# A change to a kernel

A Trainium2 kernel in raw Bass. Each change is traced through the code before it is run; then its result is given, and at the end why.

## The inputs

From the reference program:

~~~python
D_MODEL = 1024
BATCH = 1
SEQ = 2048
DEPTH = 1
N_MIXERS = 3
NORM_EPS = 1e-6
NEG_INF = -1e30
RWKV_HEAD_DIM = 64
RWKV_HEADS = D_MODEL // RWKV_HEAD_DIM
DECAY_LORA = 64
ICLR_LORA = 64
VALUE_LORA = 32
GATE_LORA = 128
RWKV_GN_EPS = 64e-5
N_RWKV_LAYERS = len(range(0, DEPTH, N_MIXERS))
N_VRES = N_RWKV_LAYERS - 1
NSA_HEADS = 16
NSA_KV_GROUPS = 2
NSA_HEAD_DIM = D_MODEL // NSA_HEADS
CMP_BLOCK = 32
CMP_STRIDE = 16
CMP_HIDDEN = 256
SLC_BLOCK = 64
SLC_TOPK = 16
WINDOW = 512
Q_BLOCK = 128
FORCE_BONUS = 1e4
NSA_IN_DIM = NSA_HEADS * NSA_HEAD_DIM + 6 * NSA_KV_GROUPS * NSA_HEAD_DIM + 3 * NSA_HEADS
N_NSA_LAYERS = len(range(1, DEPTH, N_MIXERS))
GLA_HEADS = 4
GLA_KEY_DIM = D_MODEL // 2
GLA_VAL_DIM = D_MODEL
GLA_GATE_LORA = 16
GLA_TAU = 16.0
GLA_CHUNK = 64
GLA_NORM_EPS = 1e-5
GLA_IN_DIM = 2 * GLA_KEY_DIM + 2 * GLA_VAL_DIM + GLA_GATE_LORA
N_GLA_LAYERS = len(range(2, DEPTH, N_MIXERS))
D_FF = 2816
FFN_CONV = 3
~~~

The reference program's inputs, by name, type and shape:

~~~text
x: float32 [1, 2048, 1024]
norm_g: float32 [1, 4, 1024]
ffn_w_in: float32 [1, 1024, 5632]
ffn_conv_w: float32 [1, 3, 2816]
ffn_conv_b: float32 [1, 2816]
ffn_w_out: float32 [1, 2816, 1024]
rwkv_mu: float32 [1, 6, 1024]
rwkv_w_rkv: float32 [1, 3, 1024, 1024]
rwkv_w0: float32 [1, 1024]
rwkv_w1: float32 [1, 1024, 64]
rwkv_w2: float32 [1, 64, 1024]
rwkv_a0: float32 [1, 1024]
rwkv_a1: float32 [1, 1024, 64]
rwkv_a2: float32 [1, 64, 1024]
rwkv_g1: float32 [1, 1024, 128]
rwkv_g2: float32 [1, 128, 1024]
rwkv_k_k: float32 [1, 1024]
rwkv_k_a: float32 [1, 1024]
rwkv_r_k: float32 [1, 16, 64]
rwkv_ln_w: float32 [1, 1024]
rwkv_ln_b: float32 [1, 1024]
rwkv_w_o: float32 [1, 1024, 1024]
rwkv_v0: float32 [0, 1024]
rwkv_v1: float32 [0, 1024, 32]
rwkv_v2: float32 [0, 32, 1024]
nsa_w_in: float32 [0, 1024, 1840]
nsa_cmp_w1: float32 [0, 2, 2048, 256]
nsa_cmp_b1: float32 [0, 2, 256]
nsa_cmp_w2: float32 [0, 2, 256, 64]
nsa_cmp_pe: float32 [0, 2, 32, 64]
nsa_w_o: float32 [0, 1024, 1024]
gla_w_in: float32 [0, 1024, 3088]
gla_a_up: float32 [0, 16, 512]
gla_a_bias: float32 [0, 512]
gla_norm_w: float32 [0, 256]
gla_w_o: float32 [0, 1024, 1024]
~~~

## The kernel

This version passes the check below. Parts that the changes do not touch are left out, as marked.

~~~python
import concourse.bass as bass
from concourse import mybir
from contextlib import ExitStack
import numpy as np
f32 = mybir.dt.float32
f16 = mybir.dt.float16
bf16 = mybir.dt.bfloat16
u32 = mybir.dt.uint32
f32r = mybir.dt.float32r
ALU = mybir.AluOpType
ACT = mybir.ActivationFunctionType
P = 128
D = 1024
S = 2048
KC = D // P
# ... lines 16 to 20 left out
FC = F // P
NORM_EPS = 1e-6
GN_EPS = 64e-5
CREDIT = 64
# ... lines 25 to 31 left out
def constants(nc, ctx, a):
# ... lines 33 to 40 left out
    with ExitStack() as c:
        rows = c.enter_context(nc.sbuf_tensor("vec_rows", [P, P], f32))
        pv = c.enter_context(nc.psum_tensor("pv", [P, P], f32))
        sem = lambda n: c.enter_context(nc.semaphore(n))
        rows_loaded, built, transposed, copied = sem("rows_loaded"), sem("built"), sem("transposed"), sem("copied")
        with nc.Block() as block:
# ... lines 47 to 77 left out
            def _(dve):
# ... lines 79 to 83 left out
                nc.vector.tensor_scalar(k.one_less_ka[:, :], k.vec[:, K_A:K_A + KC], -1.0, 1.0,
                                        ALU.mult, ALU.add).then_inc(copied, 1)
                dve.wait_ge(copied, 4)
    return k
def project(nc, k, a, scratch):
    T = 256
    NT = S // T
    TB = T // P
    assert TB == T // C
    x_rows = a["x"][0, :, :].rearrange("(n p) d -> n p d", p=P)
    with ExitStack() as c:
        sb = lambda n, s, d=f32: c.enter_context(nc.sbuf_tensor(n, s, d))
        ps = lambda n: c.enter_context(nc.psum_tensor(n, [P, 512], f32))
        sem = lambda n: nc.alloc_semaphore(name=n)
# ... lines 98 to 118 left out
        def csem(n):
            credited.append(sem(n))
            return credited[-1]
# ... lines 122 to 139 left out
        with nc.Block() as block:
            @block.gpsimd
            def _(pool):
                for s in credited:
                    pool.sem_inc(s, CREDIT)
        with nc.Block() as block:
            @block.sync
            def _(sp):
# ... lines 148 to 157 left out
                def load_x(tt):
                    sp.wait_ge(xt_ready, CREDIT + 2 * TB * tt)
                    sp.dma_start(xb[:, :, :], x_rows[bass.ts(tt, TB), :, :].rearrange("n p d -> p n d"))\
                      .then_inc(x_loaded, 16)
                def store_rows(tt):
                    for p in range(KC):
                        sp.wait_ge(rows_ready, CREDIT + KC * tt + p + 1)
                        sp.dma_start(scratch[bass.ts(tt, TB), p, :, :].rearrange("c q r -> q c r"),
# ... lines 166 to 185 left out
            def _(act):
# ... lines 187 to 195 left out
                def tile(tt, last):
                    def take_k(p):
# ... lines 198 to 200 left out
                        nc.scalar.activation(kT[:, p, :], pP[p % 2][:, 0:T], ACT.Copy).then_inc(proj_taken, 1)
# ... lines 202 to 206 left out
                        nc.scalar.activation(sq[:, :], kT[:, p, :], ACT.Square,
                                             scale=k.vec[:, K_K + p:K_K + p + 1]).then_inc(sq_ready, 1)
# ... lines 209 to 213 left out
                    nc.scalar.activation(hid_a[:, :], pX[1][0:LA, 0:T], ACT.Copy).then_inc(hid_taken, 1)
                    act.wait_ge(hid_ready, CREDIT + 3 * tt + 3)
                    nc.scalar.activation(hid_g[:, :], pH[:, 0:T], ACT.Tanh, scale=0.5).then_inc(hid_taken, 1)
                    act.wait_ge(ss_taken, CREDIT + KC * (tt + 1))
                    nc.scalar.activation(rnorm[:, :, :], rnorm[:, :, :], ACT.Sqrt).then_inc(norm_root, 1)
                    for p in range(KC):
# ... lines 220 to 223 left out
                        nc.scalar.activation(tw[:, :], pZ[:, 0:T], ACT.Tanh, bias=k.w0_half[:, p:p + 1],
                                             scale=0.5).then_inc(zw_taken, 1)
                        act.wait_ge(rk_ready, CREDIT + n)
                        nc.scalar.activation(ta[:, :], pZ[:, T:2 * T], ACT.Tanh, bias=k.a0_half[:, p:p + 1],
                                             scale=0.5).then_inc(za_taken, 1)
                        act.wait_ge(proj_ready, CREDIT + 3 * KC * tt + KC + 2 * p + 1)
                        act.wait_ge(bonus_ready, CREDIT + n)
                        nc.scalar.activation(rS[:, :], pP[0][:, 0:T], ACT.Copy).then_inc(proj_taken, 1)
# ... lines 232 to 234 left out
                        nc.scalar.activation(gS[:, :], pG[:, 0:T], ACT.Copy).then_inc(gate_taken, 1)
                        act.wait_ge(proj_ready, CREDIT + 3 * KC * tt + KC + 2 * p + 2)
                        nc.scalar.activation(rows[:, :, SV:SV + C], pP[1][:, 0:T].rearrange("q (c t) -> q c t", t=C),
                                             ACT.Copy).then_inc(proj_taken, 1)
                        act.wait_ge(cm_ready, CREDIT + n + 1)
                        nc.scalar.activation(e_in[:, :], cm[:, :], ACT.Exp).then_inc(exp_ready, 1)
                        nc.scalar.activation(e_out[:, :], cm[:, :], ACT.Exp, scale=-1.0).then_inc(exp_ready, 1)
# ... lines 242 to 255 left out
            def _(dve):
                V = nc.vector
                dve.wait_ge(set_up, 4)
                def norm_x(tt):
                    dve.wait_ge(x_squared, CREDIT + TB * (tt + 1))
                    V.tensor_scalar(xsq[:, :], xsq[:, :], 1.0 / D, NORM_EPS, ALU.mult, ALU.add).then_inc(mean_ready, 1)
# ... lines 262 to 280 left out
                def blend(tt, n, m):
# ... lines 282 to 288 left out
                    for q in range(KC):
                        last = V.scalar_tensor_tensor(
                            out=mix[n % 2][:, q, :], in0=xx[:, q, :],
                            scalar=k.vec[:, MU + m * KC + q:MU + m * KC + q + 1],
                            in1=yT[:, q, 1:T + 1], op0=ALU.mult, op1=ALU.add)
                    last.then_inc(mix_ready, 1)
                def tile(tt, last):
# ... lines 296 to 304 left out
                    V.tensor_scalar(hid_g[:, :], hid_g[:, :], 0.5, 0.5, ALU.mult, ALU.add).then_inc(hid_g_ready, 1)
                    blend(tt, 5, 3)
                    dve.wait_ge(norm_root, CREDIT + tt + 1)
                    for p in range(KC):
# ... lines 309 to 314 left out
                        V.tensor_scalar(lw[:, :], tw[:, :], -0.5 * DECAY, -0.5 * DECAY, ALU.mult, ALU.add)\
# ... lines 316 to 318 left out
                        V.tensor_tensor_scan(cum[:, :], not_first[:, :], lw[:, :], 0.0, ALU.mult, ALU.add)\
# ... lines 320 to 331 left out
                        V.tensor_scalar(ta[:, :], ta[:, :], 0.5, 0.5, ALU.mult, ALU.add).then_inc(rate_ready, 1)
                        dve.wait_ge(rate_ready, CREDIT + n + 1)
                        V.tensor_scalar(kn[:, :], ta[:, :], k.vec[:, K_A + p:K_A + p + 1], k.one_less_ka[:, p:p + 1],
                                        ALU.mult, ALU.add).then_inc(kn_ready, 1)
# ... lines 336 to 358 left out
                        V.scalar_tensor_tensor(out=rows[:, :, SBV:SBV + C], in0=by_chunk(cx),
                                               scalar=k.vec[:, LN_B + p:LN_B + p + 1], in1=by_chunk(gS),
                                               op0=ALU.add, op1=ALU.mult).then_inc(rows_ready, 1)
# ... lines 362 to 450 left out
def recur(nc, k, scratch, gated):
# ... lines 452 to 458 left out
    with ExitStack() as c:
        sb = lambda n, s, d=f32: c.enter_context(nc.sbuf_tensor(n, s, d))
        sem = lambda n: nc.alloc_semaphore(name=n)
# ... lines 462 to 478 left out
        scale = sb("scale", [P, KC, 1])
# ... lines 480 to 505 left out
        def csem(n):
            credited.append(sem(n))
            return credited[-1]
# ... lines 509 to 535 left out
        held = sem("held")
# ... lines 537 to 540 left out
        with nc.Block() as block:
            @block.gpsimd
            def _(pool):
                for s in credited:
                    pool.sem_inc(s, CREDIT)
        with nc.Block() as block:
            @block.gpsimd
            def _(pool):
# ... lines 549 to 552 left out
                for t in att_b + att_k + arx + zt + z + y + [scale]:
# ... lines 554 to 581 left out
                def finish(i, slot):
                    for q in range(Q):
# ... lines 584 to 592 left out
                        G.tensor_tensor(yg[q][:, :, :], yg[q][:, :, :], rows[slot][:, pairs, SBV:SBV + C], ALU.add)\
                         .then_inc(yg_ready, 1)
                with pool.Fori(0, NI // 2) as j:
                    for u in range(2):
# ... lines 597 to 599 left out
                        pool.sem_inc(held, 1)
# ... lines 601 to 613 left out
                        for q in range(Q):
                            wait_taken(pool, q, i, "mv")
                            pool.sem_inc(held, 1)
# ... lines 617 to 621 left out
            def _(sp):
                def store(i):
                    for q in range(Q):
                        sp.wait_ge(yg_ready, CREDIT + Q * i + q + 1)
                        sp.dma_start(gated[bass.ds(i, 1), q * QP:(q + 1) * QP, :, :].rearrange("o p q r -> q (o p) r"),
                                     yg[q][:, :, :]).then_inc(yg_stored, 16)
                sp.wait_ge(masks, set_up["n"])
                with sp.Fori(0, NI // 2) as j:
                    for u in range(2):
                        i = 2 * j + u
                        sp.wait_ge(yg_ready, CREDIT + Q * i)
                        sp.dma_start(rows[u][:, :, :], scratch[bass.ds(i, 1), :, :, :].rearrange("o p q r -> q (o p) r"))\
# ... lines 634 to 638 left out
            def _(act):
                def copy(q, i, name, out, in_, scale=1.0, last=True):
                    wait_filled(act, q, i, name)
                    ins = nc.scalar.activation(out, in_, ACT.Copy, scale=scale)
                    if last:
                        ins.then_inc(took["act"][q], 1)
                def center(i):
                    for q in range(Q):
# ... lines 647 to 649 left out
                        nc.scalar.activation(yc[q][:, :, :], got, ACT.Copy)
                        nc.scalar.activation(yn[q][:, :, :], got, ACT.Square).then_inc(took["act"][q], 1)
                def deviation(i):
                    for q in range(Q):
                        wait_filled(act, q, i, "var")
                        nc.scalar.activation(yn[q][:, :, :], bank_of(q, "var")[:, 0:QP * C]
                                             .rearrange("p (a t) -> p a t", t=C), ACT.Sqrt,
                                             bias=eps[:, :], scale=1.0 / HD).then_inc(took["act"][q], 1)
                act.wait_ge(masks, set_up["n"])
                with act.Fori(0, NI // 2) as j:
                    for u in range(2):
# ... lines 661 to 673 left out
                        for q in range(Q):
                            wait_taken(act, q, i, "b1")
                            nc.scalar.activation(lT16[q][:, :, :].rearrange("p (a h) t -> p a h t", h=2),
                                                 att_b[q][:, :, :, 0:C], ACT.Copy).then_inc(lT_ready[q], 1)
# ... lines 678 to 680 left out
                        for m in LEVELS:
                            for q in range(Q):
                                copy(q, i, f"u{m}", u16[q][:, :, :],
                                     bank_of(q, f"u{m}")[:, :].rearrange("p (h t) -> p h t", t=C), scale=-1.0)
# ... lines 685 to 695 left out
            def _(dve):
# ... lines 697 to 702 left out
                def grow(q, m, table, mask, b, part):
                    dve.sem_inc(held, 1)
# ... lines 705 to 713 left out
                V.scalar_tensor_tensor(out=centre[:, :], in0=k.ones_head[:, :], scalar=-1.0 / HD, in1=k.ident[:, :],
                                       op0=ALU.mult, op1=ALU.add).then_inc(masks, 1)
                with dve.Fori(0, NI // 2) as j:
                    for u in range(2):
                        i = 2 * j + u
                        for name, dst, p in (("b0", att_b, 0), ("k0", att_k, 0), ("b1", att_b, 1), ("k1", att_k, 1)):
                            for q in range(Q):
# ... lines 721 to 723 left out
                                dve.sem_inc(held, 1)
# ... lines 725 to 742 left out
                        for n in range(2):
# ... lines 744 to 747 left out
                            for q in range(Q):
# ... lines 749 to 753 left out
                                V.tensor_tensor(flat(sol[q]), flat(sol[q]), bank_of(q, f"d{n}")[:, :], ALU.add)\
# ... lines 755 to 757 left out
                        V.tensor_tensor(scale[:, :, :], scale[:, :, :], rows[u][:, :, SM:SM + 1], ALU.mult)\
                         .then_inc(scale_ready, 1)
                        dve.wait_ge(scale_ready, CREDIT + 2 * i + 1)
                        for q in range(Q):
                            wait_taken(dve, q, i - 1, "zn")
                            wait_filled(dve, q, i, "d1")
                            for p in range(QP):
                                V.scalar_tensor_tensor(
                                    out=z[q][:, p, :], in0=zt[q][:, p, :], scalar=scale[:, q * QP + p, :],
# ... lines 767 to 769 left out
                        V.tensor_copy(scale[:, :, :], rows[u][:, :, SE:SE + 1]).then_inc(scale_ready, 1)
# ... lines 771 to 776 left out
                        for q in range(Q):
                            wait_filled(dve, q, i, "zn")
                            V.tensor_tensor(zt[q][:, :, :], z[q][:, :, :],
                                            bank_of(q, "zn")[:, 0:QP * P].rearrange("p (a d) -> p a d", a=QP),
                                            ALU.add).then_inc(took["dve"][q], 1)
# ... lines 782 to 918 left out
def attend_out(nc, k, a, gated, h_dram, y2_dram):
# ... lines 920 to 925 left out
    with ExitStack() as c:
        sb = lambda n, s, d=f32: c.enter_context(nc.sbuf_tensor(n, s, d))
        ps = lambda n: c.enter_context(nc.psum_tensor(n, [P, 512], f32))
        sem = lambda n: nc.alloc_semaphore(name=n)
# ... lines 930 to 937 left out
        rs = [sb(f"rs{s}", [P, 1]) for s in range(2)]
# ... lines 939 to 943 left out
        y2 = [sb(f"y2_{s}", [P, 2, KC, P], f32r) for s in range(2)]
# ... lines 945 to 948 left out
        def csem(n):
            credited.append(sem(n))
            return credited[-1]
# ... lines 952 to 954 left out
        rs_ready = csem("rs_ready"); scaled = csem("scaled"); h_ready = csem("h_ready"); squared2 = csem("squared2")
# ... lines 956 to 960 left out
        with nc.Block() as block:
            @block.gpsimd
            def _(pool):
                for s in credited:
                    pool.sem_inc(s, CREDIT)
# ... lines 966 to 971 left out
        with nc.Block() as block:
            @block.sync
            def _(sp):
                def load_g(n, s):
                    sp.dma_start(g_raw[s][:, :, :], gated[bass.ds(n + 1, 1), :, :, :].rearrange("o p q r -> q (o p) r"))\
                      .then_inc(g_loaded[s], 16)
                def load_x(n, s):
                    sp.dma_start(xr[s][:, :], x_rows[bass.ds(n, 1), :, :].rearrange("o p d -> p (o d)"))\
                      .then_inc(xr_loaded[s], 16)
                def step(n, s, first=False, load=True):
# ... lines 982 to 984 left out
                    if not first:
                        sp.wait_ge(y2_lo, CREDIT + n)
                        sp.dma_start(y2_dram[:, :, :, bass.ds((n - 1) * P, P)], y2[1 - s][:, :, :, :].bitcast(f32))\
                          .then_inc(y2_stored[1 - s], 16)
                    sp.wait_ge(h_ready, CREDIT + 2 * (n + 1))
                    sp.dma_start(h_dram[bass.ds(n, 1), :, :].rearrange("o p d -> p (o d)"), h[s][:, :])\
# ... lines 991 to 1008 left out
                sp.dma_start(y2_dram[:, :, :, (NB - 1) * P:NB * P], y2[1][:, :, :, :].bitcast(f32)).then_inc(y2_stored[1], 16)
# ... lines 1010 to 1013 left out
            def _(pool):
                nc.gpsimd.memset(eps[:, :], NORM_EPS).then_inc(eps_set, 1)
                with pool.Fori(0, NB // 2) as j:
                    for s in range(2):
                        pool.wait_ge(y2_hi, CREDIT + 2 * j + s + 1)
                        nc.gpsimd.tensor_tensor(y2[s][:, LO, :, :], y2_raw[:, :, :], y2[s][:, HI, :, :].bitcast(f32),
                                                ALU.subtract).then_inc(y2_lo, 1)
            @block.tensor
            def _(pe):
# ... lines 1023 to 1030 left out
                def step(n, s, first=False, last=False):
                    pe.wait_ge(g_lo, CREDIT + n + 1)
                    pe.wait_ge(scaled, CREDIT + 2 * (n - 1))
# ... lines 1034 to 1055 left out
            def _(act):
                def high(n, s):
                    act.wait_ge(g_loaded[s], CREDIT + 8 * (n + 2 - s))
                    act.wait_ge(o_made, CREDIT + 2 * (n - 1))
                    nc.scalar.activation(g[s][:, HI, :, :], g_raw[s][:, :, :], ACT.Copy).then_inc(g_hi, 1)
                def high_y2(n, s):
                    act.wait_ge(y2_made, CREDIT + 2 * (n + 1))
                    act.wait_ge(y2_stored[s], CREDIT + 8 * (n - s))
                    nc.scalar.activation(y2[s][:, HI, :, :], y2_raw[:, :, :], ACT.Copy).then_inc(y2_hi, 1)
                def step(n, s, first=False, last=False):
# ... lines 1066 to 1074 left out
                    act.wait_ge(scaled, CREDIT + 2 * (n - 1))
                    nc.scalar.activation(rs[s][:, :], ss[s][:, 0:1], ACT.Sqrt, bias=eps[:, :], scale=1.0 / D)\
# ... lines 1077 to 1082 left out
                    nc.scalar.activation(rs2[s][:, :], ss2[s][:, :], ACT.Sqrt, bias=eps[:, :], scale=1.0 / D)\
# ... lines 1084 to 1088 left out
                for q in range(KC):
                    act.wait_ge(w_loaded[q], 16)
                    nc.scalar.activation(w[:, HI, q, :], w_raw[:, q, :], ACT.Copy).then_inc(w_hi, 1)
# ... lines 1092 to 1094 left out
            def _(dve):
# ... lines 1096 to 1100 left out
                def take_y2(n, s):
                    dve.wait_ge(y2_lo, CREDIT + n)
                    for i in range(2):
                        dve.wait_ge(t_made, CREDIT + 2 * n + i + 1)
                        V.tensor_tensor(y2_raw[:, 4 * i:4 * i + 4, :], pT[s][i][:, :].rearrange("p (c t) -> p c t", t=P),
                                        k.vec[:, G2 + 4 * i:G2 + 4 * i + 4].unsqueeze(2).to_broadcast([P, 4, P]),
                                        ALU.mult).then_inc(y2_made, 1)
                def step(n, s, first=False, last=False):
                    if not last:
                        low(n + 1, 1 - s)
                    dve.wait_ge(squared, CREDIT + 2 * (n + 1))
                    V.tensor_tensor(ss[s][:, 0:1], ss[s][:, 0:1], ss[s][:, 1:2], ALU.add).then_inc(mean1, 1)
                    dve.wait_ge(root1, CREDIT + n + 1)
                    V.reciprocal(rs[s][:, :], rs[s][:, :]).then_inc(rs_ready, 1)
                    dve.wait_ge(rs_ready, CREDIT + n + 1)
                    dve.wait_ge(h_stored[s], CREDIT + 8 * (n - s))
                    for half in range(HALVES):
                        cols = slice(half * 512, (half + 1) * 512)
                        V.scalar_tensor_tensor(out=h[s][:, cols], in0=pO[s][half][:, :], scalar=rs[s][:, :],
                                               in1=post_g[:, cols], op0=ALU.mult, op1=ALU.mult).then_inc(scaled, 1)
                    dve.wait_ge(xr_loaded[s], CREDIT + 8 * (n + 2 - s))
                    for half in range(HALVES):
                        cols = slice(half * 512, (half + 1) * 512)
                        dve.wait_ge(scaled, CREDIT + 2 * n + half + 1)
                        V.tensor_tensor(h[s][:, cols], h[s][:, cols], xr[s][:, cols], ALU.add).then_inc(h_ready, 1)
                    if not first:
                        take_y2(n - 1, 1 - s)
                    dve.wait_ge(root2, CREDIT + n + 1)
                    V.reciprocal(rs2[s][:, :], rs2[s][:, :]).then_inc(rs2_ready, 1)
                    dve.wait_ge(rs2_ready, CREDIT + n + 1)
                    dve.wait_ge(t_made, CREDIT + 2 * (n - 1))
                    V.tensor_scalar(hn[s][:, :], h[s][:, :], rs2[s][:, :], None, ALU.mult).then_inc(hn_ready, 1)
                low(0, 0)
                for q in range(KC):
                    dve.wait_ge(w_hi, q + 1)
                    V.tensor_tensor(w[:, LO, q, :], w_raw[:, q, :], w[:, HI, q, :].bitcast(f32), ALU.subtract)\
                     .then_inc(w_lo, 1)
                dve.wait_ge(post_loaded, 16)
                steps(dve, step)
                take_y2(NB - 1, 1)
def ffn(nc, k, a, h_dram, y2_dram, out):
    T = 512
    NT = S // T
    TB = T // P
    HALVES = D // 512
    ITEMS = 2 * FC
    HI, LO = 0, 1
    PASSES = ((HI, HI), (HI, LO), (LO, HI))
    w_in = a["ffn_w_in"][0, :, :].rearrange("(c p) f -> p c f", p=P)
    w_out = a["ffn_w_out"][0, :, :].rearrange("(c p) f -> c p f", p=P)
    out_rows = out[0, :, :].rearrange("(n p) d -> n p d", p=P)
    with ExitStack() as c:
        sb = lambda n, s, d=f32: c.enter_context(nc.sbuf_tensor(n, s, d))
        sem = lambda n: nc.alloc_semaphore(name=n)
        post_g = sb("post_g3", [P, D])
        y2 = sb("y2_split", [P, 2, KC, T], f32r)
        w_raw = [sb(f"w_raw{s}", [P, 2, KC * P]) for s in range(2)]
        w = [sb(f"w_split{s}", [P, 2, 2, KC * P], f32r) for s in range(2)]
        acts = sb("acts", [P, FC, T])
        act = [sb(f"act_split{s}", [P, 2, T], f32r) for s in range(2)]
        halo = sb("halo", [P, FC, 2])
        gate = [sb(f"gate{s}", [P, T + 2]) for s in range(2)]
        conv = [sb(f"conv{s}", [P, T]) for s in range(2)]
        conv_rows = sb("conv_rows", [4 * FC, P])
        conv_vec = sb("conv_vec", [P, 4, FC])
        o_sb = sb("o_sb", [P, TB, D])
        hb = sb("hb", [P, TB, D])
        squares = [sb(f"squares_f{s}", [P, 512]) for s in range(2)]
        ss = sb("ss_f", [P, TB, HALVES]); ss_sum = sb("ss_sum", [P, TB]); rs = sb("rs_f", [P, TB]); eps = sb("eps_f", [P, 1])
        po = [[c.enter_context(nc.psum_tensor(f"po{b}_{h}", [P, 512], f32)) for h in range(HALVES)] for b in range(TB)]
        pg, pu = [po[s][0] for s in range(2)], [po[s][1] for s in range(2)]
        credited = []
        def csem(n):
            credited.append(sem(n))
            return credited[-1]
        w_out_loaded = [csem(f"w_out_loaded{s}") for s in range(2)]; w_in_loaded = [csem(f"w_in_loaded{s}") for s in range(2)]
        y2_loaded = sem("y2_loaded"); hb_loaded = sem("hb_loaded"); stored = sem("out_stored")
        hi_made = csem("w_hi_made"); lo_made = csem("w_lo_made"); item_done = csem("item_done")
        act_hi_made = csem("act_hi_made"); act_lo_made = csem("act_lo_made")
        gate_made = csem("gate_made"); gate_copied = csem("gate_copied"); halo_in = csem("halo_in")
# ... lines 1181 to 1187 stand in the diff
            @block.gpsimd
            def _(pool):
                for s in credited:
                    pool.sem_inc(s, CREDIT)
        with nc.Block() as block:
            @block.sync
            def _(sp):
                def load_in(m, f, s, slot_sem=None):
                    sp.wait_ge(lo_made, CREDIT + m - 1)
                    sp.dma_start(w_raw[s][:, 0, :].rearrange("p (c f) -> p c f", f=P), w_in[:, :, bass.ts(f, P)])\
                      .then_inc(w_in_loaded[s], 16)
                    sp.dma_start(w_raw[s][:, 1, :].rearrange("p (c f) -> p c f", f=P), w_in[:, :, bass.ds(f * P + F, P)])\
                      .then_inc(w_in_loaded[s], 16)
                sp.dma_start(conv_rows[0:3 * FC, :], a["ffn_conv_w"][0, :, :].rearrange("w (c p) -> (w c) p", p=P))\
                  .then_inc(conv_loaded, 16)
                sp.dma_start(conv_rows[3 * FC:4 * FC, :], a["ffn_conv_b"][0, :].rearrange("(c p) -> c p", p=P))\
                  .then_inc(conv_loaded, 16)
                with sp.Fori(0, NT) as tt:
                    m0 = ITEMS * tt
                    with sp.Fori(0, FC // 2) as g:
                        for s in range(2):
                            load_in(m0 + 2 * g + s, 2 * g + s, s)
                    with sp.Fori(0, FC // 2) as g:
                        for s in range(2):
                            f = 2 * g + s
                            sp.wait_ge(lo_made, CREDIT + m0 + FC + f - 1)
                            sp.dma_start(w_raw[s][:, 0, :], w_out[bass.ds(f, 1), :, :].rearrange("o p d -> p (o d)"))\
                              .then_inc(w_out_loaded[s], 16)
                load_in(ITEMS * NT, 0, 0)
            @block.gpsimd
# ... lines 1218 to 1234 stand in the diff
                            .then_inc(stored, 16)
                pool.dma_start(hb[:, :, :], h_dram[0:TB, :, :].rearrange("n p d -> p n d")).then_inc(hb_loaded, 16)
                with pool.Fori(0, NT - 1) as tt:
                    tile(tt, False)
                    pool.wait_ge(stored, 16 * TB * (tt + 1))
                    pool.sem_inc(held, 1)
                    pool.dma_start(hb[:, :, :], h_dram[bass.ds(TB * (tt + 1), TB), :, :].rearrange("n p d -> p n d"))\
                        .then_inc(hb_loaded, 16)
                tile(NT - 1, True)
                pool.wait_ge(stored, 16 * TB * NT)
                for s in range(2):
                    pool.wait_ge(w_in_loaded[s], CREDIT + 32 * (FC // 2 * NT + 1 - s))
            @block.tensor
            def _(pe):
                pe.wait_ge(conv_loaded, 32)
                nc.tensor.transpose(po[0][0][:, 0:4 * FC], conv_rows[:, :], k.ident[0:4 * FC, 0:4 * FC]).then_inc(conv_t, 1)
                pe.wait_ge(set_up, 3)
                with pe.Fori(0, NT) as tt:
                    with pe.Fori(0, FC // 2) as g:
# ... lines 1254 to 1260 stand in the diff
                            for part, bank in ((0, pg[s]), (1, pu[s])):
                                if part == 1:
                                    pe.wait_ge(act_ready, CREDIT + n - 1)
                                for q in range(KC):
                                    for j, (x, y) in enumerate(PASSES):
                                        mm = nc.tensor.matmul(bank[:, :], w[s][:, x, part, q * P:(q + 1) * P],
                                                              y2[:, y, q, :], start=(q == 0 and j == 0),
                                                              stop=(q == KC - 1 and j == 2))
                                mm.then_inc((gate_made, item_done)[part], 1)
                    def outputs(f, s, first=False, last=False):
                        pe.wait_ge(lo_made, CREDIT + ITEMS * tt + FC + f + 1)
                        pe.wait_ge(act_lo_made, CREDIT + FC * tt + f + 1)
                        for b in ((0, 1, 2, 3) if last else (2, 3, 0, 1)):
                            if first:
                                if b < 2:
                                    pe.wait_ge(act_ready, CREDIT + FC * (tt + 1) - 1 + b)
                                pe.wait_ge(squared, CREDIT + HALVES * TB * tt)
                                pe.wait_ge(taken, CREDIT + HALVES * TB * tt)
                            for j, (x, y) in enumerate(PASSES):
                                for half in range(HALVES):
                                    mm = nc.tensor.matmul(po[b][half][:, :], act[s][:, x, b * P:(b + 1) * P],
                                                          w[s][:, y, 0, half * 512:(half + 1) * 512],
                                                          start=(first and j == 0), stop=(last and j == 2))
                            if last and b < TB - 1:
                                mm.then_inc(o_made, 1)
                        mm.then_inc(item_done, 1)
                    outputs(0, 0, first=True)
                    outputs(1, 1)
                    with pe.Fori(1, FC // 2 - 1) as g:
                        for s in range(2):
                            outputs(2 * g + s, s)
                    outputs(FC - 2, 0)
                    outputs(FC - 1, 1, last=True)
            def wait_block(eng, tt, b):
                if b < TB - 1:
                    eng.wait_ge(o_made, CREDIT + (TB - 1) * tt + b + 1)
                else:
                    eng.wait_ge(item_done, CREDIT + ITEMS * (tt + 1))
            @block.scalar
            def _(sc):
                def hi_in(m, n, s):
                    sc.wait_ge(w_in_loaded[s], CREDIT + 32 * (n + 1))
                    sc.wait_ge(item_done, CREDIT + m - 1)
                    nc.scalar.activation(w[s][:, HI, :, :], w_raw[s][:, :, :], ACT.Copy).then_inc(hi_made, 1)
                def hi_out(tt, f, g, s):
                    sc.wait_ge(w_out_loaded[s], CREDIT + 16 * (FC // 2 * tt + g + 1))
                    sc.wait_ge(item_done, CREDIT + ITEMS * tt + FC + f - 1)
                    nc.scalar.activation(w[s][:, HI, 0, :], w_raw[s][:, 0, :], ACT.Copy).then_inc(hi_made, 1)
                    sc.wait_ge(act_ready, CREDIT + FC * tt + f + 1)
                    nc.scalar.activation(act[s][:, HI, :], acts[:, bass.ds(f, 1), :].rearrange("p o t -> p (o t)"),
                                         ACT.Copy).then_inc(act_hi_made, 1)
                def gate_silu(tt, f, s):
                    n = FC * tt + f
                    sc.wait_ge(gate_made, CREDIT + n + 1)
                    sc.wait_ge(conv2, CREDIT + n - 1)
                    sc.wait_ge(halo_out, CREDIT + n - 1)
                    nc.scalar.activation(gate[s][:, 2:T + 2], pg[s][:, :], ACT.Copy).then_inc(gate_copied, 1)
                    sc.wait_ge(conv2, CREDIT + n + 1)
                    nc.scalar.activation(conv[s][:, :], conv[s][:, :], ACT.Silu).then_inc(silu_ready, 1)
                sc.wait_ge(set_up, 2)
                hi_in(0, 0, 0)
                with sc.Fori(0, NT) as tt:
                    with sc.Fori(0, FC // 2 - 1) as g:
                        hi_in(ITEMS * tt + 2 * g + 1, FC // 2 * tt + g, 1)
                        gate_silu(tt, 2 * g, 0)
                        hi_in(ITEMS * tt + 2 * g + 2, FC // 2 * tt + g + 1, 0)
                        gate_silu(tt, 2 * g + 1, 1)
                    hi_in(ITEMS * tt + FC - 1, FC // 2 * tt + FC // 2 - 1, 1)
                    gate_silu(tt, FC - 2, 0)
                    hi_out(tt, 0, 0, 0)
                    gate_silu(tt, FC - 1, 1)
                    with sc.Fori(0, FC // 2 - 1) as g:
                        hi_out(tt, 2 * g + 1, g, 1)
                        hi_out(tt, 2 * g + 2, g + 1, 0)
                    hi_out(tt, FC - 1, FC // 2 - 1, 1)
                    hi_in(ITEMS * (tt + 1), FC // 2 * (tt + 1), 0)
                    sc.wait_ge(summed, CREDIT + tt)
                    for b in range(TB):
                        wait_block(sc, tt, b)
                        for half in range(HALVES):
                            sc.wait_ge(squared, CREDIT + HALVES * (TB * tt + b) + half - 1)
# ... lines 1342 to 1353 stand in the diff
                def lo_in(m, s):
                    dve.wait_ge(hi_made, CREDIT + m + 1)
                    V.tensor_tensor(w[s][:, LO, :, :], w_raw[s][:, :, :], w[s][:, HI, :, :].bitcast(f32), ALU.subtract)\
                     .then_inc(lo_made, 1)
                def lo_out(tt, f, s):
                    dve.wait_ge(hi_made, CREDIT + ITEMS * tt + FC + f + 1)
                    V.tensor_tensor(w[s][:, LO, 0, :], w_raw[s][:, 0, :], w[s][:, HI, 0, :].bitcast(f32), ALU.subtract)\
                     .then_inc(lo_made, 1)
                    dve.wait_ge(act_hi_made, CREDIT + FC * tt + f + 1)
                    V.tensor_tensor(act[s][:, LO, :], acts[:, bass.ds(f, 1), :].rearrange("p o t -> p (o t)"),
                                    act[s][:, HI, :].bitcast(f32), ALU.subtract).then_inc(act_lo_made, 1)
                def conv_gate(tt, f, s):
                    n = FC * tt + f
                    weight = lambda x: conv_vec[:, x, bass.ds(f, 1)]
                    dve.wait_ge(conv2, CREDIT + n - 1)
                    V.tensor_scalar(gate[s][:, 0:2], halo[:, bass.ds(f, 1), :].rearrange("p o t -> p (o t)"),
                                    1.0, None, ALU.mult).then_inc(halo_in, 1)
                    dve.wait_ge(gate_copied, CREDIT + n + 1)
                    dve.wait_ge(act_ready, CREDIT + n - 1)
                    V.tensor_scalar(conv[s][:, :], gate[s][:, 2:T + 2], weight(2), weight(3), ALU.mult, ALU.add)\
                     .then_inc(conv0, 1)
                    dve.wait_ge(halo_in, CREDIT + n + 1)
                    V.tensor_scalar(halo[:, bass.ds(f, 1), :].rearrange("p o t -> p (o t)"),
                                    gate[s][:, T:T + 2], 1.0, None, ALU.mult)\
                     .then_inc(halo_out, 1)
                    dve.wait_ge(conv0, CREDIT + n + 1)
                    V.scalar_tensor_tensor(out=conv[s][:, :], in0=gate[s][:, 1:T + 1], scalar=weight(1),
                                           in1=conv[s][:, :], op0=ALU.mult, op1=ALU.add).then_inc(conv1, 1)
                    dve.wait_ge(conv1, CREDIT + n + 1)
                    V.scalar_tensor_tensor(out=conv[s][:, :], in0=gate[s][:, 0:T], scalar=weight(0),
                                           in1=conv[s][:, :], op0=ALU.mult, op1=ALU.add).then_inc(conv2, 1)
                    dve.wait_ge(silu_ready, CREDIT + n + 1)
                    dve.wait_ge(item_done, CREDIT + ITEMS * tt + f + 1)
                    dve.wait_ge(act_lo_made, CREDIT + FC * tt)
                    V.tensor_tensor(acts[:, bass.ds(f, 1), :].rearrange("p o t -> p (o t)"), conv[s][:, :],
                                    pu[s][:, :], ALU.mult).then_inc(act_ready, 1)
                dve.wait_ge(conv_t, 1)
                dve.wait_ge(set_up, 2)
                V.tensor_copy(conv_vec[:, :, :].rearrange("p w c -> p (w c)"), po[0][0][:, 0:4 * FC]).then_inc(set_up, 1)
                dve.wait_ge(set_up, 3)
                dve.wait_ge(post_loaded, 16)
                lo_in(0, 0)
                with dve.Fori(0, NT) as tt:
                    with dve.Fori(0, FC // 2 - 1) as g:
                        for s in range(2):
                            lo_in(ITEMS * tt + 2 * g + s + 1, 1 - s)
                            conv_gate(tt, 2 * g + s, s)
                    lo_in(ITEMS * tt + FC - 1, 1)
                    conv_gate(tt, FC - 2, 0)
                    lo_out(tt, 0, 0)
                    conv_gate(tt, FC - 1, 1)
                    with dve.Fori(0, FC // 2 - 1) as g:
                        for s in range(2):
                            lo_out(tt, 2 * g + s + 1, 1 - s)
                    lo_out(tt, FC - 1, 1)
                    lo_in(ITEMS * (tt + 1), 0)
                    dve.wait_ge(out_ready, CREDIT + TB * tt)
                    for b in range(TB):
                        wait_block(dve, tt, b)
                        for half in range(HALVES):
                            cols = slice(half * 512, (half + 1) * 512)
                            dve.wait_ge(squared, CREDIT + HALVES * (TB * tt + b) + half + 1)
                            V.tensor_tensor(o_sb[:, b, cols], po[b][half][:, :], post_g[:, cols], ALU.mult)\
                             .then_inc(taken, 1)
                    dve.wait_ge(squared, CREDIT + HALVES * TB * (tt + 1))
                    dve.wait_ge(root, CREDIT + tt)
                    V.tensor_tensor(ss_sum[:, :], ss[:, :, 0], ss[:, :, 1], ALU.add).then_inc(summed, 1)
                    dve.wait_ge(root, CREDIT + tt + 1)
                    V.reciprocal(rs[:, :], rs[:, :]).then_inc(rs_ready, 1)
def trunk(nc: bass.Bass, a, out):
    scratch = nc.dram_tensor("scratch_rows", [NCH, KC, P, ROW], f32, kind="Internal").ap()
    gated = nc.dram_tensor("gated", [NCH + 1, KC, P, C], f32, kind="Internal").ap()
    h_dram = nc.dram_tensor("h_dram", [S // P, P, D], f32, kind="Internal").ap()
    y2_dram = nc.dram_tensor("y2_dram", [P, 2, KC, S], f32, kind="Internal").ap()
    with ExitStack() as ctx:
        k = constants(nc, ctx, a)
        with nc.cleanup_on_exit():
            project(nc, k, a, scratch)
        with nc.cleanup_on_exit():
            recur(nc, k, scratch, gated)
        with nc.cleanup_on_exit():
            attend_out(nc, k, a, gated, h_dram, y2_dram)
        with nc.cleanup_on_exit():
            ffn(nc, k, a, h_dram, y2_dram, out)
# ... lines 1438 to 1455 left out
~~~

## The check

Each version is built for the chip and then run in the instruction-level simulator with its race detector on. The run must end, and the outputs must be finite and agree with the reference within bounds. A version can fail by a data race, a semaphore race, a deadlock, NaN or inf, wrong values, a read of memory that it has not written, or a refusal by the build. The simulator fills memory that was never written with NaN and refuses most reads of bytes that still belong to an earlier tile.

## Change 1, to the kernel above

~~~diff
--- before.py
+++ after.py
@@ -1181,7 +1181,7 @@
         halo_out = csem("halo_out"); conv0 = csem("conv0"); conv1 = csem("conv1"); conv2 = csem("conv2")
         silu_ready = csem("silu_ready"); act_ready = csem("act_ready")
         o_made = csem("o_made"); squared = csem("squared_f"); taken = csem("taken_f"); summed = csem("summed_f")
-        root = csem("root_f"); rs_ready = csem("rs_ready_f"); scaled = csem("scaled_f"); out_ready = csem("out_ready")
+        root = csem("root_f"); rs_ready = csem("rs_ready_f"); out_ready = csem("out_ready")
         conv_loaded = sem("conv_loaded"); conv_t = sem("conv_t"); set_up = sem("set_up_f"); post_loaded = sem("post_loaded")
         held = sem("held_f")
         with nc.Block() as block:
@@ -1218,17 +1218,22 @@
             def _(pool):
                 nc.gpsimd.memset(eps[:, :], NORM_EPS).then_inc(set_up, 1)
                 nc.gpsimd.memset(halo[:, :, :], 0.0).then_inc(set_up, 1)
-                pool.dma_start(y2[:, :, :, :].bitcast(f32), y2_dram[:, :, :, 0:T]).then_inc(y2_loaded, 16)
+                for q in range(KC):
+                    pool.dma_start(y2[:, :, q, :].bitcast(f32), y2_dram[:, :, q, 0:T]).then_inc(y2_loaded, 16)
                 pool.dma_start(post_g[:, :], a["norm_g"][0, 3:4, :].to_broadcast([P, D])).then_inc(post_loaded, 16)
                 def tile(tt, last):
                     if not last:
-                        pool.wait_ge(item_done, CREDIT + ITEMS * tt + FC)
-                        pool.sem_inc(held, 1)
-                        pool.dma_start(y2[:, :, :, :].bitcast(f32), y2_dram[:, :, :, bass.ds((tt + 1) * T, T)]).then_inc(y2_loaded, 16)
+                        for q in range(KC):
+                            pool.wait_ge(item_done, CREDIT + ITEMS * tt + FC + 2 * q)
+                            pool.sem_inc(held, 1)
+                            pool.dma_start(y2[:, :, q, :].bitcast(f32), y2_dram[:, :, q, bass.ds((tt + 1) * T, T)])\
+                                .then_inc(y2_loaded, 16)
                     pool.wait_ge(hb_loaded, 16 * (tt + 1))
+                    pool.wait_ge(rs_ready, CREDIT + tt + 1)
+                    pool.sem_inc(held, 1)
                     for b in range(TB):
-                        pool.wait_ge(scaled, CREDIT + TB * tt + b + 1)
-                        nc.gpsimd.tensor_tensor(hb[:, b, :], hb[:, b, :], o_sb[:, b, :], ALU.add).then_inc(out_ready, 1)
+                        nc.gpsimd.scalar_tensor_tensor(out=hb[:, b, :], in0=o_sb[:, b, :], scalar=rs[:, b:b + 1],
+                                                       in1=hb[:, b, :], op0=ALU.mult, op1=ALU.add).then_inc(out_ready, 1)
                         pool.wait_ge(out_ready, CREDIT + TB * tt + b + 1)
                         pool.sem_inc(held, 1)
                         pool.dma_start(out_rows[bass.ds(TB * tt + b, 1), :, :].rearrange("o p d -> p (o d)"), hb[:, b, :])\
@@ -1254,7 +1259,7 @@
                         for s in range(2):
                             n = FC * tt + 2 * g + s
                             pe.wait_ge(lo_made, CREDIT + ITEMS * tt + 2 * g + s + 1)
-                            pe.wait_ge(y2_loaded, 16 * (tt + 1))
+                            pe.wait_ge(y2_loaded, 16 * KC * (tt + 1))
                             pe.wait_ge(gate_copied, CREDIT + n - 1)
                             pe.wait_ge(squared, CREDIT + HALVES * (TB * (tt - 1) + s + 1))
                             pe.wait_ge(taken, CREDIT + HALVES * (TB * (tt - 1) + s + 1))
@@ -1342,12 +1347,8 @@
                             nc.scalar.activation(squares[half][:, :], po[b][half][:, :], ACT.Square,
                                                  accum_out=ss[:, b, half:half + 1]).then_inc(squared, 1)
                     sc.wait_ge(summed, CREDIT + tt + 1)
-                    sc.wait_ge(scaled, CREDIT + TB * tt)
+                    sc.wait_ge(out_ready, CREDIT + TB * tt)
                     nc.scalar.activation(rs[:, :], ss_sum[:, :], ACT.Sqrt, bias=eps[:, :], scale=1.0 / D).then_inc(root, 1)
-                    sc.wait_ge(rs_ready, CREDIT + tt + 1)
-                    for b in range(TB):
-                        nc.scalar.activation(o_sb[:, b, :], o_sb[:, b, :], ACT.Copy, scale=rs[:, b:b + 1])\
-                          .then_inc(scaled, 1)
             @block.vector
             def _(dve):
                 V = nc.vector
~~~

### Trace

1. Hunks in order.
 - The semaphore `scaled` of `ffn` goes.
 - The y2 load becomes KC = 8 DMAs, one per q, all on `y2_loaded`. The reload in `tile` is split likewise, each part behind its own `item_done` wait.
 - Pool waits `rs_ready`, then runs `scalar_tensor_tensor` over `o_sb`, `rs`, `hb`.
 - PE's wait becomes `16 * KC * (tt + 1)`.
 - ACT waits `out_ready` before the Sqrt, and its four scaling copies with their `rs_ready` wait go.

2. Constants: F = 2816 gives FC = 22 and ITEMS = 44. T = 512, NT = 4, TB = 4, HALVES = 2, CREDIT = 64. `scaled` is used nowhere in the printed `ffn` after the change; the `scaled` in `attend_out` is that function's own.

3. y2 shapes. `y2[:, :, q, :]` is [128, 2, 512] of f32r viewed as f32. The source `y2_dram[:, :, q, 0:T]` is [128, 2, 512] f32. For q = 0..7 the slices cover all of [P, 2, 8, 512], so nothing stays unwritten. The step in partitions is dim 0 alone. Source and destination are both f32 as viewed, so no cast arises.

4. Counts on `y2_loaded`. The first batch gives 8 * 16 = 128, and PE at tt=0 waits 128. Tile 0's reload brings 256, and PE at tt=1 waits 256. Tile 2's reload brings 512, and PE at tt=3 waits 512. Tile 3 has `last` true and loads nothing. Can an increment of a later batch fill an earlier wait? The Trainium skill's page "DMA: Bandwidth & Descriptors" warns that DMAs in flight sharing one semaphore can satisfy an intermediate count. Batch tt+1 starts only after `item_done` reaches 64 + 44*tt + 22. PE reaches that only after its wait for 128*(tt+1), which needs every increment of batch tt. The wait is for the full sum each time, so no substitution can occur.

5. Overwrite of y2. The q=0 reload waits 64 + 44*tt + 22: all 22 up-projections of the tile have completed. Every item's `part` 1 matmul increments `item_done` after its gate part, and matmuls complete in program order, so all reads of y2 for all q are over. Higher q wait for 24, 26, up to 36, which only delays them. The `outputs` matmuls read `act` and `w`, not y2. Does the delay block anything? Count 36 is met after outputs f = 0..13, and those wait on `lo_made`, `act_lo_made`, `act_ready`, `squared` and `taken` from ACT and DVE. None waits on this tile's Pool work.

6. Pool arithmetic. `o_sb` is written by DVE with `.then_inc(taken, 1)`; Pool waits `rs_ready` at 64 + tt + 1, not `taken`. Is `o_sb` finished? DVE issues the eight takes, then the `ss_sum` add (`summed`), then waits `root` and runs the reciprocal. `root` needs ACT's Sqrt, which waits for `summed`. The skill's PSUM page says the VectorE queue is strict FIFO, and its VectorE page says a next op that is held does not start until the pipe empties. That emptying is not itself a visibility fence for a neighbour's read; here two later completed DVE instructions and a round trip through ACT stand between the take and Pool. The completion of the add, and then of the reciprocal, covers the takes. `rs` itself is written by that reciprocal, whose completion makes `rs_ready`.

7. `hb`. `pool.wait_ge(hb_loaded, 16 * (tt + 1))` precedes the first read. Block b is read and written in place at equal addresses, followed by the `out_ready` wait before its store. The reload waits `stored` at 64*(tt+1), which is four stores times 16 per tile. Tile 3 ends with `stored` at 256. The first trip, a middle trip and the last agree.

8. Removed waits, WAR on `rs`. ACT's Sqrt of tile tt overwrites `rs` while Pool may read tile tt-1's values. `sc.wait_ge(out_ready, CREDIT + TB * tt)` demands 64 at tt=0 (credit), 68 at tt=1, 76 at tt=3. Each `out_ready` increment follows a Pool read of `rs[:, b:b + 1]`, so 4*tt covers all of them. Those reads followed `rs_ready` at tt, so the preceding reciprocal is ordered as well. The removed `rs_ready` wait on ACT guarded only the copies and this point.

9. WAR on `o_sb`: DVE waits `out_ready` at 64 + 4*tt before the next tile's takes, and Pool is now the sole reader, with `out_ready` after each read. `ss` is guarded by `summed` at 64 + tt before ACT's squares. `ss_sum` is guarded on DVE by `root` at 64 + tt. None of these leaned on the removed copies.

10. Deadlock question. ACT in tile tt needs Pool's four adds of tile tt-1. Pool gives them after `rs_ready` at tt, which came from DVE and ACT in tile tt-1. Pool's y2 reload of tile tt-1 precedes them and depends only on outputs 0..13 of that tile. PE's tile tt waits for that reload. Every edge points back to an earlier event, so the cycle is absent. `out_ready` is incremented by Pool alone, and `rs_ready` by DVE alone.

11. Operand rules. The new Pool op takes `o_sb`, `hb` and `rs`, all SBUF f32, with a [128, 1] scalar, so the ban on PSUM operands is respected. Each Q7 core works on its own partitions, so Pool in sequence has no cross-core read. All inputs start at partition 0, so differing start quadrants do not occur. Whether the build accepts `scalar_tensor_tensor` on this engine is something the Trainium skill does not say; no printed line shows it on Pool.

12. Values: old code computed (o·rs) then + hb; new code computes o·rs + hb in one op, the same quantity up to rounding. The `held` increments have no printed waiter.

13. Weighing. No ordering fault was found. The riskiest new access is Pool's read of `o_sb` and `rs`, closed by `pool.wait_ge(rs_ready, CREDIT + tt + 1)`, with `sc.wait_ge(out_ready, CREDIT + TB * tt)` closing the overwrite. The residual risk is a build refusal of the new Pool instruction. The forecast is a pass.

Verdict before the run: it passes the check (chance of passing: 77 in 100).

### Result

The version was refused by the build.

~~~text
ValueError: I-7410: Engine Pool is invalid for TensorScalarPtr instruction. Must be DVE. A scalar_tensor_tensor runs only on the Vector engine (DVE), and the compiler refuses the program. Use nc.vector.scalar_tensor_tensor
  line 1438, in trunk: ffn(nc, k, a, h_dram, y2_dram, out)
  line 1217, in ffn: @block.gpsimd
  line 1243, in _: tile(tt, False)
  line 1235, in tile: nc.gpsimd.scalar_tensor_tensor(out=hb[:, b, :], in0=o_sb[:, b, :], scalar=rs[:, b:b + 1],
~~~

## Trying a fix

The message names `nc.gpsimd.scalar_tensor_tensor` in `tile`, reached from `tile(tt, False)`: it lowers to TensorScalarPtr, and the build accepts a `scalar_tensor_tensor` only on DVE. I-7410 is the refused instruction's name, and the other numbers are line numbers. The change set this off by replacing Pool's `tensor_tensor` with the fused form; no count or order is involved. Steps 11 and 13 left this engine question open. The remaining `scalar_tensor_tensor` calls printed are on `V` or `nc.vector`. A repair must run the multiply and add on an allowed engine, after `rs` is complete and `hb` is loaded, and raise `out_ready` once per block. DVE keeps the single fused instruction and already makes `o_sb` and `rs`. Splitting it on Pool would need a wait or an explicit drain between the multiply and the add.

~~~diff
--- before.py
+++ after.py
@@ -1230,9 +1230,5 @@
                                 .then_inc(y2_loaded, 16)
                     pool.wait_ge(hb_loaded, 16 * (tt + 1))
-                    pool.wait_ge(rs_ready, CREDIT + tt + 1)
-                    pool.sem_inc(held, 1)
                     for b in range(TB):
-                        nc.gpsimd.scalar_tensor_tensor(out=hb[:, b, :], in0=o_sb[:, b, :], scalar=rs[:, b:b + 1],
-                                                       in1=hb[:, b, :], op0=ALU.mult, op1=ALU.add).then_inc(out_ready, 1)
                         pool.wait_ge(out_ready, CREDIT + TB * tt + b + 1)
                         pool.sem_inc(held, 1)
@@ -1422,4 +1418,9 @@
                     dve.wait_ge(root, CREDIT + tt + 1)
                     V.reciprocal(rs[:, :], rs[:, :]).then_inc(rs_ready, 1)
+                    dve.wait_ge(rs_ready, CREDIT + tt + 1)
+                    dve.wait_ge(hb_loaded, 16 * (tt + 1))
+                    for b in range(TB):
+                        V.scalar_tensor_tensor(out=hb[:, b, :], in0=o_sb[:, b, :], scalar=rs[:, b:b + 1],
+                                               in1=hb[:, b, :], op0=ALU.mult, op1=ALU.add).then_inc(out_ready, 1)
 def trunk(nc: bass.Bass, a, out):
     scratch = nc.dram_tensor("scratch_rows", [NCH, KC, P, ROW], f32, kind="Internal").ap()
~~~

The fused instruction now runs on DVE after `rs_ready` and `hb_loaded`, and Pool stores each block after its `out_ready` count. Four increments per tile remain, so the waits of ACT and DVE at `CREDIT + TB * tt` still fit. The new DVE wait needs only the `hb` reload issued after the previous tile's stores, so no cycle forms. No memory is added. The remaining risk is a fault hidden in the split y2 loads, whose totals and order hold. Chance of passing: 90 in 100.

The patched version passed the check.

The run confirms that the build takes the fused operation on DVE and that the patched version agrees with the reference; it was not run on a chip. The patch cures the fault, but Pool gives up the multiply and add, and DVE now waits for `hb_loaded`. The forecast says this wait "needs only the `hb` reload"; in tile 0 it needs the initial load.

## Why change 1 failed

The build's own rule decides the case: a `scalar_tensor_tensor` runs on the Vector engine and on no other. The rule comes from the message. Before the change, ACT scaled `o_sb` with `ACT.Copy` and `scale=rs[:, b:b + 1]`, and Pool ran the plain `nc.gpsimd.tensor_tensor` with `ALU.add`. Neither engine was asked for the fused form.

On a chip. The build refuses this version, so no program exists and nothing reaches a chip.

The trace in hindsight. Step 11 found the doubtful place, whether the build accepts `scalar_tensor_tensor` on Pool, and noted that "no printed line shows it on Pool", but left the question open. Step 13 went wrong: it named a build refusal as the residual risk and still forecast a pass.

The printed code gave a hint, not a proof. Every printed `scalar_tensor_tensor` of the passing kernel was issued as `V.scalar_tensor_tensor` in a vector block, while the printed Pool arithmetic was `memset` and `tensor_tensor`. A fused form new to its engine deserved more weight than the ordering questions.

The counts recheck: 128, 256 and 512 on `y2_loaded`; `item_done` at 22 to 36 above its base; `out_ready` at 64, 68 and 76. Step 10's statement that `out_ready` is incremented by Pool alone fits change 1; in the patched version Pool gives only the initial credit and DVE the increments per block. Its statement that `rs_ready` is incremented by DVE alone leaves out the initial credit, which Pool gives; the conclusion on deadlock does not rest on it.

To carry over. When a change moves a `scalar_tensor_tensor` to Pool, or fuses a Pool multiply and add into one, check first that the operation is allowed on that engine: the build takes it only on the Vector engine. Leave no such question open in a forecast.
